# A change to a kernel

A Trainium2 kernel in raw Bass. Each change is traced through the code before it is run; then its result is given, and at the end why.

## The inputs

From the reference program:

~~~python
D_MODEL = 2048
BATCH = 1
SEQ = 256
DEPTH = 1
ATTN_WIDTH = D_MODEL // 2
ATTN_HEAD_DIM = 128
N_ATTN_HEADS = ATTN_WIDTH // ATTN_HEAD_DIM
SSM_WIDTH = D_MODEL - ATTN_WIDTH
SSM_HEAD_DIM = 64
N_SSM_HEADS = SSM_WIDTH // SSM_HEAD_DIM
N_SSM_GROUPS = 2
SSM_HEADS_PER_GROUP = N_SSM_HEADS // N_SSM_GROUPS
D_STATE = 128
SSM_CONV = 4
SSM_CHUNK = 256
SSM_CONV_CH = SSM_WIDTH + 2 * N_SSM_GROUPS * D_STATE
MOBA_BLOCK = 256
MOBA_TOPK = 3
MOBA_Q_CHUNK = 32
REL_BUCKETS = 32
REL_MAX_DIST = 128
FFN_DIM = 5632
FFN_CONV = 3
IN_COLS = 3 * ATTN_WIDTH + 2 * SSM_WIDTH + 2 * N_SSM_GROUPS * D_STATE + N_SSM_HEADS
EPS = 1e-6
D_MIX = D_MODEL
D_RWKV = D_MIX // 2
RWKV_HEAD = 64
RWKV_HEADS = D_RWKV // RWKV_HEAD
D_POOL = D_MIX - D_RWKV
POOL_WINDOWS = (2, 4, 8, 16)
N_POOL_GROUPS = len(POOL_WINDOWS)
POOL_GROUP = D_POOL // N_POOL_GROUPS
DECAY_LORA = max(32, int(round(1.8 * D_RWKV ** 0.5 / 32)) * 32)
AAA_LORA = max(32, int(round(1.8 * D_RWKV ** 0.5 / 32)) * 32)
def setup_inputs(seed=0):
    out = dict(first_inputs(seed))
    for name, value in second_inputs(seed + 1).items():
        if name != "x":
            out[name + "_2"] = value
    return out
def setup_inputs(seed=0):
    import zlib
    import numpy as np
    out = dict(_drawn_inputs(seed))
    spreads = {}
    factors = {'b_ada': 3.378,
     'norm_mix_g': 2.854,
     'attn_norm_g': 4.889,
     'conv_ssm_b': 8.0,
     'd_skip': 21.514,
     'ssm_norm_g': 4.38,
     'norm_ffn_g': 3.214,
     'conv_ffn_b': 8.0,
     'b_ada_2': 3.534,
     'w2_2': 2.808,
     'a0_2': 5.474,
     'ln_x_w_2': 5.15,
     'ln_x_b_2': 33.223,
     'pool_b_2': 21.428,
     'conv_b_2': 8.0,
     'pool_scale_2': 3.737,
     'norm2_g_2': 3.203}
    for name, (base, spread) in spreads.items():
        noise = np.random.default_rng([zlib.crc32(name.encode()), seed]).standard_normal(out[name].shape)
        drawn = base * np.exp(spread * noise) if base else spread * noise
        out[name] = jnp.asarray(drawn.astype(out[name].dtype))
    for name, factor in factors.items():
        out[name] = (out[name] * factor).astype(out[name].dtype)
    return out
~~~

## The kernel

This version passes the check below. Parts that the changes do not touch are left out, as marked.

~~~python
from contextlib import ExitStack
import numpy as np
import concourse.bass as bass
from concourse import mybir
F32 = mybir.dt.float32
F32R = mybir.dt.float32r
ALU = mybir.AluOpType
ACT = mybir.ActivationFunctionType
AX_X = mybir.AxisListType.X
P = 128
D = 2048
T = 256
KT = D // P
WIDTH = 1024
# ... lines 15 to 17 left out
EPS = 1e-6
# ... lines 19 to 27 left out
LN2 = float(np.log(2.0))
# ... lines 29 to 35 stand in the diff
C_LORA, C_POOL, C_RKV, OUT2, UP2A, UP2B = 36, 38, 42, 54, 70, 82
# ... lines 37 to 40 left out
U_OUT1 = U_IN1 + 32
# ... lines 42 to 53 left out
UNITS = U_DN2B + 2 * FFN_B - 2
# ... lines 55 to 58 left out
def slot_of(i, u0):
    return (u0 + i) % 4
# ... lines 61 to 71 left out
NPAR = _n
# ... lines 73 to 122 left out
def build_program(nc, a, out):
    with ExitStack() as ctx:
        def sem(name):
            return ctx.enter_context(nc.semaphore(name))
        def sb(stack, name, shape, dt=F32):
            return stack.enter_context(nc.sbuf_tensor(name, shape, dt))
        with ExitStack() as under:
            w_lo = sb(under, "w_lo", [P, 4, UNIT], F32R)
# ... lines 131 to 133 left out
        w_hi = sb(ctx, "w_hi", [P, 4, UNIT], F32R)
        ada_raw = sb(ctx, "ada_raw", [P, 2, D])
        ada_c = sb(ctx, "ada_c", [P, D])
# ... lines 137 to 141 left out
        with ExitStack() as under:
            kept_lo = sb(under, "kept_lo", [P, 2, UNIT], F32R)
        with ExitStack() as under:
            kept_raw = sb(under, "kept_raw", [P, 2, UNIT])
# ... lines 146 to 149 left out
        with ExitStack() as under:
            sb(under, "before_kept_hi", [P, KT, T])
            kept_hi = sb(under, "kept_hi", [P, 2, UNIT], F32R)
# ... lines 153 to 158 left out
        h_both = sb(ctx, "h_both", [P, 2, KT, T], F32R)
        h_hi, h_lo = h_both[:, 0], h_both[:, 1]
        par = sb(ctx, "par", [P, NPAR])
# ... lines 162 to 167 stand in the diff
            scan_m = sb(under, "scan_m", [P, T])
# ... lines 169 to 171 left out
        rstd = sb(ctx, "rstd", [P, 2, T])
        tmp = sb(ctx, "tmp", [P, 4, T])
        ps = ctx.enter_context(nc.psum_tensor("ps", [P, 8, 512], F32))
# ... lines 175 to 184 left out
        with ExitStack() as s:
# ... lines 186 to 196 left out
            with ExitStack() as t:
                bias = [sb(t, "bias", [P, 4, T]), bias_b]
# ... lines 199 to 242 left out
        cs_rows = nc.dram_tensor("cs_rows", [SSM_HEADS, T], F32, kind="Internal")
        scratch = nc.dram_tensor("bias_rows", [HEADS, 384], F32, kind="Internal")
# ... lines 245 to 247 left out
        par_in, c_in, c2_in, x_in, relb_in = sem("par_in"), sem("c_in"), sem("c2_in"), sem("x_in"), sem("relb_in")
        hi_ready, lo_ready = sem("hi_ready"), sem("lo_ready")
        units_used = sem("units_used")
        act_evac, dve_evac = sem("act_evac"), sem("dve_evac")
        ada_done, c_ready = sem("ada_done"), sem("c_ready")
        first_loaded = [sem(f"first_loaded{i}") for i in range(4)]
        dve_step = sem("dve_step")
        sq_ready, sq_used, var_ready, root_ready, rstd_ready = (
            sem("sq_ready"), sem("sq_used"), sem("var_ready"), sem("root_ready"), sem("rstd_ready"))
        n_t, n_full, n_hi, n_lo = sem("n_t"), sem("n_full"), sem("n_hi"), sem("n_lo")
# ... lines 258 to 275 left out
        def S(name):
            if name not in made:
                made[name] = sem(name)
            return made[name]
        SCORE_BANK = (4, 5, 6, 7, 1, 2, 3, 4)
# ... lines 281 to 286 stand in the diff
            return conv_y[:].rearrange("p a b t -> p (a b t)")[:, 2 * T * (k % 4):2 * T * (k % 4) + n * T]
# ... lines 288 to 296 left out
        def bank(b, a0=0, a1=T):
            return ps[:, b, a0:a1]
        def chunk_runs(eng, c0, c1, e0, body):
            n = (c1 - c0) // 2
            if n >= 2:
                with eng.Fori(0, n) as i:
                    body(i * 2 + c0, (e0 + c0) % 2)
                    body(i * 2 + (c0 + 1), (e0 + c0 + 1) % 2)
                c0 += 2 * n
            for c in range(c0, c1):
                body(c, (e0 + c) % 2)
# ... lines 308 to 312 left out
        def _(sp):
            def load_w(u, slot, first=False):
                if not first:
                    sp.wait_ge(units_used, u - 1)
                src = a["w_stream"][bass.ds(u, 1)].rearrange("a p n -> p (a n)")
                sp.dma_start(w_raw[:, slot], src).then_inc(w_loaded[slot], 16)
# ... lines 319 to 327 left out
            def load_first_ada(q):
                if q >= 4:
# ... lines 330 to 339 stand in the diff
                if k >= 8:
                    sp.wait_ge(units_used, U_QK + k - 5)
# ... lines 342 to 355 stand in the diff
            sp.dma_start(ident[:], a["consts"][:, CCOL["ident"]:CCOL["ident"] + P]).then_inc(con_in, 16)
            sp.dma_start(tri[:], a["consts"][:, CCOL["tri"]:CCOL["tri"] + T]).then_inc(con_in, 16)
            sp.dma_start(relb[:], a["rel_bias"]).then_inc(relb_in, 16)
            units(KT, U_OUT1)
# ... lines 360 to 363 left out
            sp.wait_ge(units_used, U_OUT1 + 2)
            for q in range(4):
                src = bass.AP(tensor=cs_rows, offset=4 * q * T, ap=[[0, P], [T, 4], [1, T]])
                sp.dma_start(cs_b[:, 4 * q:4 * q + 4], src).then_inc(side_loaded[q], 16)
# ... lines 368 to 371 left out
            for b in range(2):
# ... lines 373 to 376 left out
                src = bass.AP(tensor=scratch, offset=b * 4 * 384, ap=[[1, P], [384, 4], [1, T]])
# ... lines 378 to 384 stand in the diff
            load_kept("mid", 1)
            units(U_DN1B + 12, U_LORA + 4)
            sp.wait_ge(n_lo, N_H2 + 4)
            sp.dma_start(recip[:].rearrange("p a t -> p (a t)"), a["consts"][:, CCOL["recip"]:CCOL["recip"] + 1024]).then_inc(pool_in, 16)
            def load_lora_wa(i):
                src = a["lora_wa"][2 * i:2 * i + 2].rearrange("a p n -> p a n")
                sp.dma_start(lora_wa[:], src).then_inc(lora_wa_in, 16)
            def load_lora_g(i):
                src = a["lora_g"][2 * i:2 * i + 2].rearrange("a p k n -> p a k n")
                sp.dma_start(lora_g[:], src).then_inc(lora_g_in, 16)
            load_lora_g(0)
            sp.wait_ge(n_lo, N_POOL)
# ... lines 397 to 621 left out
        @block.tensor
# ... lines 623 to 635 stand in the diff
                return mm(o, lo, r_hi, start=False, stop=last, **kw)
            def wide(b, hi, lo, k, first, both=h_both, big=h_hi):
# ... lines 638 to 640 left out
            def chunk(u0, e0, n0, kind, n_all=UNITS, i0=0, added=None):
                def body(c, par_):
                    pe.wait_ge(act_evac, c + (e0 + 1))
                    pe.wait_ge(dve_evac, c + (e0 + 1))
                    for i in range(i0, 4):
                        pe.wait_ge(lo_ready, 4 * c + (u0 + i + 1))
                        pe.wait_ge(n_lo, min(n0 + (16 if kind == "tile" else 4 * i + 4), n_all))
                        w_h, w_l = w_hi[:, slot_of(i, u0)], w_lo[:, slot_of(i, u0)]
                        if kind == "tile":
                            for k in range(KT):
                                w = slice(k * P, k * P + P)
                                last = three(bank(4 * par_ + i), w_h[:, w], w_l[:, w], h_hi[:, k], h_lo[:, k],
                                             k == 0, k == KT - 1)
                        elif kind == "wide" and added is not None and i == 0:
                            for j in range(4):
                                pe.wait_ge(down_out, 16 * added + 8 + j + 1)
                                for k in range(4):
                                    w = slice(k * 512 + j * P, k * 512 + j * P + P)
                                    last = wide(4 * par_ + j, w_h[:, w], w_l[:, w], k, k == 0)
                        elif kind == "wide":
                            for j in range(4):
                                for kk in range(4):
                                    k = 4 * i + kk
                                    w = slice(kk * 512 + j * P, kk * 512 + j * P + P)
                                    last = wide(4 * par_ + j, w_h[:, w], w_l[:, w], k, k == 0)
                        elif kind == "cols":
                            for j in range(4):
                                for kk in range(4):
                                    k = 4 * i + kk
                                    w = slice(kk * 512 + j * P, kk * 512 + j * P + P)
                                    last = three(bank(4 * par_ + j), w_h[:, w], w_l[:, w], h_hi[:, k],
                                                 h_lo[:, k], k == 0, k == KT - 1)
                        else:
                            for kk in range(4):
                                k = 4 * i + kk
                                w = slice(kk * 512, kk * 512 + 512)
                                for j in range(2):
                                    o, t = ps[:, 4 * par_ + j, :], slice(j * P, j * P + P)
                                    mm(o, h_hi[:, k, t], w_h[:, w], start=k == 0, stop=False)
                                    mm(o, h_lo[:, k, t], w_h[:, w], start=False, stop=False)
                                    last = mm(o, h_hi[:, k, t], w_l[:, w], start=False, stop=k == KT - 1)
                        last.then_inc(units_used, 1)
                return body
            def down(d, u0, hc0, e_next, n, name=None):
# ... lines 685 to 691 stand in the diff
                def tile(b, w_h, w_l, f0, first):
                    for f in range(2):
                        w = slice(f * 1024 + b * P, f * 1024 + b * P + P)
                        last = wide(b, w_h[:, w], w_l[:, w], f0 + f, first and f == 0, hid_both, hid_hi)
                    return last
                for half in range(2):
                    pe.wait_ge(act_evac, e_next + 1 + half)
                    pe.wait_ge(dve_evac, e_next + 1 + half)
                    for q in range(2):
                        pe.wait_ge(hid_lo_s, hc0 + q + 1)
                        w_h, w_l = weights(q)
                        for b in banks[4 * half:4 * half + 4]:
                            last = tile(b, w_h, w_l, 2 * q, q == 0)
                        if half:
                            last.then_inc(units_used, 1)
                for q in range(2, n):
# ... lines 708 to 711 left out
                    w_h, w_l = weights(q)
# ... lines 713 to 745 left out
            def opens(n):
                pe.wait_ge(act_evac, n + 1)
                pe.wait_ge(dve_evac, n + 1)
            def pair(u, n, k0, first, n0=None, ks=(0, 8)):
# ... lines 750 to 752 left out
                w_h, w_l = w_hi[:, u % 4], w_lo[:, u % 4]
# ... lines 754 to 760 left out
                if ks[1] == 8:
                    last.then_inc(units_used, 1)
            def lora_tile(i):
                u = U_LORA + i
                pe.wait_ge(lo_ready, u + 1)
                w_h, w_l = w_hi[:, u % 4], w_lo[:, u % 4]
                o = ps[:, (C_LORA + i // 2) % 2, (i % 2) * T:(i % 2) * T + T]
                for k in range(KT):
                    if i == 0:
                        pe.wait_ge(n_lo, N_H2 + k + 1)
                    w = slice(k * P, k * P + P)
# ... lines 772 to 777 stand in the diff
                pe.wait_ge(n_full, k + 1)
# ... lines 779 to 782 left out
                last.then_inc(units_used, 1)
# ... lines 784 to 786 left out
            pe.wait_ge(act_evac, OUT1 + 2)
            pe.wait_ge(dve_evac, OUT1 + 2)
# ... lines 789 to 815 left out
                scores(h)
# ... lines 817 to 828 stand in the diff
                last.then_inc(S("probs_turned"), 1)
            for b in range(2):
                pe.wait_ge(S("prob_t"), b + 1)
                for i in range(4):
                    h, o = 4 * b + i, 4 - 4 * b + i
                    mm(ps[:, o, 0:T], v_tok[:, 0, h * P:h * P + P], prob_t[b][:, i, 0:T], start=True, stop=False)
# ... lines 835 to 842 stand in the diff
            chunk_runs(pe, 0, FFN_A, UP1A, chunk(U_UP1A, UP1A, N_F1, "wide"))
            down(0, U_DN1A, 0, UP1B, 2 * FFN_A)
            chunk(U_UP1B, UP1B, N_F1, "wide", added=0)(0, UP1B % 2)
# ... lines 846 to 888 left out
        def wkv_act(act, A, hi_unit, evac, i):
# ... lines 890 to 897 left out
            for s, g, b in both:
# ... lines 899 to 904 stand in the diff
            act.wait_ge(dve_evac, rkv_chunk(i, 2)[0] + 3)
            if i == 3:
                act.nop().then_inc(act_evac, 16)
            for s, g, b in both:
                nc.scalar.copy(ar[s][:, 0], rkv_tile(i, 2, s)).then_inc(S("vc"), 1)
            hi_unit(units[2])
            for s, g, b in both:
                act.wait_ge(S("v_turned"), g + 1)
                nc.scalar.copy(tok[s][:, 2], ps[:, b + 2, T:512].rearrange("p (b t) -> p b t", b=2)).then_inc(S("v_tok"), 1)
# ... lines 914 to 916 left out
            for s, g, b in both:
                act.wait_ge(S("kk_floor"), g + 1)
                A(wtmp[s][:, 3], wtmp[s][:, 3], ACT.Ln, scale=float(2 ** LN_SHIFT)).then_inc(S("kk_ln"), 1)
# ... lines 920 to 974 left out
        def _(act):
            A = nc.scalar.activation
            act.nop().then_inc(act_evac, 2)
            def hi(c, i, u0):
# ... lines 979 to 982 left out
                act.wait_ge(units_used, 4 * c + (u0 + i - 1))
                nc.scalar.copy(w_hi[:, slot], w_raw[:, slot]).then_inc(hi_ready, 1)
            def hi_unit(u):
                act.wait_ge(w_loaded[u % 4], 16 * (u // 4 + 1))
                if u >= 4:
                    act.wait_ge(units_used, u - 1)
                nc.scalar.copy(w_hi[:, u % 4], w_raw[:, u % 4]).then_inc(hi_ready, 1)
            def chunk_done(c, u0):
                act.wait_ge(units_used, 4 * c + (u0 + 4 + 2))
            def stat(s, tiles, dst_free):
                act.wait_ge(n_lo, dst_free)
                for k, src in enumerate(tiles):
                    q = sq_base[s] + k
# ... lines 996 to 1004 stand in the diff
                    A(h_hi[:, dst + k], tmp[:, (n0 + k) % 4], ACT.Identity, bias=shifts[k]).then_inc(n_hi, 1)
# ... lines 1006 to 1025 left out
            def stream(u0, e0, c0, c1, evac, u_next):
                hi(c0, 2, u0)
                hi(c0, 3, u0)
                chunk_runs(act, c0 + 1, c1, e0, up_body(u0, evac))
                up_end(c1 - 1, (e0 + c1 - 1) % 2, evac, u_next)
            def none(c, par_):
# ... lines 1032 to 1042 stand in the diff
                if k >= 8:
                    act.wait_ge(units_used, U_QK + k - 5)
                    act.wait_ge(n_lo, N_H1 + k - 7)
                A(h_full(k), tmp[:, k % 4], ACT.Identity, bias=mod[:, SHIFT_M + k:SHIFT_M + k + 1]).then_inc(n_full, 1)
                act.wait_ge(n_full, k + 1)
                nc.scalar.copy(h_hi[:, k], h_full(k)).then_inc(n_hi, 1)
            hi_unit(U_QK + KT)
            act.wait_ge(units_used, U_QK + KT + 2)
# ... lines 1051 to 1053 left out
            def in1_evac(c, par_):
# ... lines 1055 to 1058 left out
                elif c < 4:
                    for i in range(4):
                        j = 4 * (c - 1) + i
                        last = A(xbc[:, j], bank(4 * par_ + i), ACT.Identity, bias=pcol("ssm_cb", j),
                                 scale=pcol("ssm_cw", 4 * j + 3))
# ... lines 1064 to 1067 left out
                else:
                    o = 512 * (c - 6)
                    nc.scalar.copy(v_tok[:, 0, o:o + 512], ps[:, 4 * par_, :]).then_inc(act_evac, 1)
            def in1_silu(c, par_):
                if 1 <= c < 4:
                    act.wait_ge(dve_evac, c + (IN1 + 3))
                    A(xbc[:, 4 * (c - 1):4 * c], xbc[:, 4 * (c - 1):4 * c], ACT.Silu).then_inc(S("xbc_silu"), 1)
            for c in range(1, 8):
# ... lines 1076 to 1080 left out
                hi(c, 3, U_IN1)
# ... lines 1082 to 1088 stand in the diff
            hi(0, 1, U_OUT1)
            def decay_diff(h):
# ... lines 1091 to 1094 left out
                for t in range(2):
# ... lines 1096 to 1101 stand in the diff
                if h + 1 < SSM_HEADS:
                    decay_diff(h + 1)
                act.wait_ge(S("decay_diff"), h + 1)
                A(lm[:, h % 4], lm[:, h % 4], ACT.Exp, scale=-1.0).then_inc(S("decay"), 1)
# ... lines 1106 to 1115 left out
            def scaled(b):
                act.wait_ge(S("att_r"), b + 1)
                for q, (o, n) in enumerate(((0, T), (T, P))):
                    for i in range(4):
                        last = A(logit[b][:, i, o:o + n], logit[b][:, i, o:o + n], ACT.Identity, bias=pcol("zero"),
                                 scale=att_r[b][:, 4 * q + i:4 * q + i + 1])
                last.then_inc(S("probs"), 1)
            def turned(b):
                act.wait_ge(S("probs_turned"), b + 1)
                nc.scalar.copy(prob_t[b][:], ps[:, 4 - 4 * b:8 - 4 * b, 0:384]).then_inc(S("prob_t"), 1)
            def attended(b):
                act.wait_ge(S("pv"), b + 1)
# ... lines 1128 to 1135 stand in the diff
            norm(N_SSM, HT, zero[:4])
            turned(1)
            attended(0)
            norm(N_SSM + 4, HT + 4, zero[:4])
# ... lines 1140 to 1146 stand in the diff
                    chunk_done(c, u0)
                    nc.scalar.copy(tmp[:], ps[:, 4 * par_:4 * par_ + 4, T:512]).then_inc(act_evac, 1)
                def taps(c, par_):
                    act.wait_ge(dve_evac, c + (e0 + 3))
                    for i in range(4):
                        o = 16 * c + 4 * i + 16 * (hc0 % (FFN_A + FFN_B))
                        last = A(conv_y[:, par_, i], tmp[:, i], ACT.Identity, bias=pc(par_name, o + 3),
                                 scale=pc(par_name, o + 2))
                    last.then_inc(S("conv_open"), 1)
                def silu(c, par_):
                    act.wait_ge(S("conv_done"), c + (hc0 + 1))
                    A(silu_g[:], conv_y[:, par_, 0:2], ACT.Silu).then_inc(hid_silu, 1)
                def upper(c, par_):
                    act.wait_ge(hid_prod, c + (hc0 + 1))
# ... lines 1161 to 1168 stand in the diff
                    act.wait_ge(S(name + "_sum"), max(k - 4, 1))
                dst, j = squares(k, n), 8 * (k // 8) + b
                last = A(dst[:, 0:T], x[:, j], ACT.Square)
# ... lines 1172 to 1202 left out
            for c in range(1, 4):
# ... lines 1204 to 1206 left out
                act.nop().then_inc(act_evac, 1)
                hi(c, 2, U_OUT1)
                hi(c, 3, U_OUT1)
            for k in (0, 4, 8):
                act.wait_ge(dve_evac, OUT1 + 3 + k // 4)
                A(mix_sq[:, k:k + 4], x[:, k:k + 4], ACT.Square).then_inc(S("mix_sq"), 1)
            hi(0, 0, U_UP1A)
            hi(0, 1, U_UP1A)
            chunk_done(3, U_OUT1)
# ... lines 1216 to 1223 stand in the diff
            hi(0, 3, U_UP1A)
            chunk_runs(act, 1, 9, UP1A, up_body(U_UP1A, ev))
            act.wait_ge(c2_in, 16)
            A(ada_c[:], ada_c[:], ACT.Silu).then_inc(c_ready, 1)
            chunk_runs(act, 9, 12, UP1A, up_body(U_UP1A, ev))
            up_end(11, (UP1A + 11) % 2, ev, U_DN1A)
# ... lines 1230 to 1237 stand in the diff
                act.wait_ge(units_used, U_LORA + tiles[-1] + 3)
                for i in tiles:
                    dst, n = ((wa_in[:], P), (g_in[:, 0], P), (g_in[0:32, 1], 32))[i]
                    last = A(dst, ps[0:n, c % 2, (i % 2) * T:(i % 2) * T + T], ACT.Identity, scale=mu1[0:n, 24 + i:25 + i])
                last.then_inc(act_evac, 1)
            def pool_evac(j):
                g, c = 3 - j, C_POOL + j
                act.wait_ge(units_used, U_POOL + 2 * j + 4)
                nc.scalar.copy(u_pool[:, 2 * g:2 * g + 2].rearrange("p a t -> p (a t)"), ps[:, c % 2, :]).then_inc(act_evac, 1)
            def rkv_evac(i, n):
                c, u = rkv_chunk(i, n)
                act.wait_ge(units_used, u + 4)
# ... lines 1250 to 1261 left out
            A(wa_in[0:64, :], wa_in[0:64, :], ACT.Tanh).then_inc(S("lora_act"), 1)
            A(g_in[:, 0], g_in[:, 0], ACT.Sigmoid).then_inc(S("lora_act"), 1)
            A(g_in[0:32, 1], g_in[0:32, 1], ACT.Sigmoid).then_inc(S("lora_act"), 1)
# ... lines 1265 to 1271 left out
            for n in range(3):
                hi_unit(U_RKV + 2 * n + 2)
                hi_unit(U_RKV + 2 * n + 3)
# ... lines 1275 to 1280 stand in the diff
                hi_unit(U_OUT2 + 10 + j)
                act.wait_ge(dve_evac, OUT2 + 8 + j + 3)
                for k in (2 * j, 2 * j + 1):
# ... lines 1284 to 1296 stand in the diff
            both = groups(i)
# ... lines 1298 to 1308 left out
            for s, g, b in both:
                ts(KK[s], rkv_tile(i, 1, s), pcol("k_k", g), None, ALU.mult).then_inc(S("kk"), 1)
# ... lines 1311 to 1453 left out
        def _(dve):
            V = nc.vector
            stt, ts, tt = V.scalar_tensor_tensor, V.tensor_scalar, V.tensor_tensor
# ... lines 1457 to 1464 left out
            def lo_unit(u):
                dve.wait_ge(hi_ready, u + 1)
                tt(w_lo[:, u % 4], w_raw[:, u % 4], w_hi[:, u % 4].bitcast(F32), ALU.subtract).then_inc(lo_ready, 1)
            def chunk_done(c, u0):
                dve.wait_ge(units_used, 4 * c + (u0 + 4 + 2))
# ... lines 1470 to 1477 left out
                ada_sum(first_pair(q), first_raw[:, q % 4])
# ... lines 1479 to 1490 stand in the diff
                    dve.wait_ge(n_lo, n0 + k0)
                    for k in range(k0, k0 + 4):
                        stt(out=tmp[:, (n0 + k) % 4], in0=src[k], scalar=gains[k], in1=rstd[:, s % 2], op0=ALU.mult,
                            op1=ALU.mult).then_inc(n_t, 1)
                    for k in range(k0, k0 + 4):
                        dve.wait_ge(n_hi, n0 + k + 1)
                        stt(out=h_lo[:, dst + k], in0=tmp[:, (n0 + k) % 4], scalar=shifts[k],
                            in1=h_hi[:, dst + k].bitcast(F32), op0=ALU.add, op1=ALU.subtract).then_inc(n_lo, 1)
# ... lines 1499 to 1555 left out
            def none(c, par_):
# ... lines 1557 to 1562 stand in the diff
            def rest(k):
                dve.wait_ge(n_hi, N_H1 + k + 1)
# ... lines 1565 to 1571 stand in the diff
                    first_ada(2 * k)
                    first_ada(2 * k + 1)
                dve.wait_ge(ada_done, 2 * k + 2)
                m, g = slice(SHIFT_M + k, SHIFT_M + k + 1), slice(k, k + 1)
# ... lines 1576 to 1581 left out
                stt(out=tmp[:, k % 4], in0=x[:, k], scalar=gain[:, g], in1=rstd[:, 0], op0=ALU.mult,
                    op1=ALU.mult).then_inc(n_t, 1)
# ... lines 1584 to 1589 stand in the diff
            for e in range(2):
                V.tensor_copy(qk[:, 8 * e + 4:8 * e + 8].rearrange("p (b a) t -> p b (a t)", b=2),
# ... lines 1592 to 1696 left out
            def logits(b):
# ... lines 1698 to 1708 left out
                V.tensor_reduce(att_m[b][:, 0:4], logit[b][:, :, 0:T], AX_X, ALU.max)
                steps.link(V.tensor_reduce(att_m[b][:, 4:8], logit[b][:, :, T:384], AX_X, ALU.max))
                ts(att_m[b][:], att_m[b][:], -1.0, None, ALU.mult).then_inc(S("logits"), 1)
            def inverse_sums(b):
# ... lines 1713 to 1721 stand in the diff
            inverse_sums(1)
            inverse(1)
            inverse(2)
            norm(N_SSM, 1, [xbc[:, k] for k in range(4)], [pcol("ssm_g", k) for k in range(4)], zero, HT)
# ... lines 1726 to 1732 stand in the diff
                def f(c, par_):
                    chunk_done(c, u0)
                    for i in range(4):
                        last = stt(out=at(x, 4 * c + i), in0=bank(4 * par_ + i), scalar=col(mod, 4 * c + (gate0 + i)),
# ... lines 1737 to 1739 left out
            def hidden(e0, hc0, par_name):
                def add(c, par_):
                    dve.wait_ge(act_evac, c + (e0 + 3))
                    tt(tmp[:], ps[:, 4 * par_:4 * par_ + 4, 0:T], tmp[:], ALU.add).then_inc(dve_evac, 1)
# ... lines 1744 to 1773 left out
            def add_square(name, n, k):
                dve.wait_ge(S(name + "_sq"), k + 1)
                if k > 1:
# ... lines 1777 to 1784 stand in the diff
                for q in range(4, n - 2 if name is not None else n):
# ... lines 1786 to 1826 left out
            V.tensor_reduce(mix_sum[:], mix_sq[:].rearrange("p k t -> p t k"), AX_X, ALU.add).then_inc(S("mix_sum"), 1)
# ... lines 1828 to 1834 stand in the diff
            ev = hidden(UP1A, 0, "fcw")
# ... lines 1836 to 1888 left out
            def pool_group(j):
# ... lines 1890 to 1893 left out
                src, dst = u_pool, pool_t
                for m in range(g + 1):
# ... lines 1896 to 1898 left out
                    src, dst = dst, (pool_t2 if dst is pool_t else pool_t)
# ... lines 1900 to 1958 left out
            dve.nop().then_inc(S("wk_free"), 2)
# ... lines 1960 to 1966 left out
            for j in range(8):
                lo_unit(U_OUT2 + 10 + j)
# ... lines 1969 to 1975 stand in the diff
            ev = hidden(UP2A, FFN_A + FFN_B, "fcw2")
            stream(U_UP2A, UP2A, 0, 8, ev, 176, 2)
            chunk_runs(dve, 8, 12, UP2A, plain_body(U_UP2A, ev))
            finish(11, UP2A, ev, U_DN2A)
            mod_bias(MODS + GATE_F, KT)
# ... lines 1981 to 1988 stand in the diff
                    op1=ALU.mult).then_inc(x_ready, 1)
        @block.gpsimd
        def _(pool):
# ... lines 1992 to 2002 left out
            def load_ada(pair, slot):
                pool.wait_ge(ada_done, pair - 1)
                src = a["ada_stream"][bass.ds(pair, 1)].rearrange("a p n -> p (a n)")
# ... lines 2006 to 2017 left out
def _units(w):
    k, n = w.shape
    return w.reshape(k // 512, 4, P, n // 512, 512).transpose(3, 0, 2, 1, 4).reshape(-1, P, UNIT)
# ... lines 2021 to 2034 left out
def lay_out(i):
    w_in, w_in2 = i["w_in"][0], i["w_in_2"][0]
# ... lines 2037 to 2039 left out
    def ffn(up, dn, order):
        u = _units(up[:, order])
        d_a, d_b = _down_units(dn[:2 * FFN_A * P]), _down_units(dn[2 * FFN_A * P:])
# ... lines 2043 to 2049 stand in the diff
              + [_pair_units(w_in2[:, 1024 * n + 256 * j:1024 * n + 256 * j + 256]) for j in range(4) for n in range(3)]
              + [_pair_units(i["w_out_2"][0][WIDTH:]), _pair_units(i["w_out_2"][0][:WIDTH])]
# ... lines 2052 to 2056 left out
    par = np.zeros((P, NPAR), np.float32)
# ... lines 2058 to 2103 left out
~~~

## The check

Each version is built for the chip and then run in the instruction-level simulator with its race detector on. The run must end, and the outputs must be finite and agree with the reference within bounds. A version can fail by a data race, a semaphore race, a deadlock, NaN or inf, wrong values, a read of memory that it has not written, or a refusal by the build. The simulator fills memory that was never written with NaN and refuses most reads of bytes that still belong to an earlier tile. The race detector takes semaphore waits and drains, with what follows from them, as order. Queue order serves between TensorE's matmuls and transposes, except in the row-tile case below; on another engine it does not order a compute instruction's write after an earlier compute instruction's read, whatever the distance. It also counts as data races, when nothing orders them, two engines on one PSUM bank and 32-partition quadrant, reads included; two matmuls from different row tiles of one tiling mode into one bank and quadrant; and two Pool instructions in which different Q7 cores both read or both write the same 16 partitions, the cores being counted from each operand's start partition. A wait on an engine's compute instruction covers its earlier compute instructions. Most reads of SBUF or PSUM bytes last written under another tensor's name are refused, padding included.

## Change 1, to the kernel above

~~~diff
--- before.py
+++ after.py
@@ -29,7 +29,8 @@
 ADA_FIRST = 32
 WKV_ADA = 170
 FFN_A, FFN_B = 12, 10
-AHEAD = 4
+AHEAD = 2
+PAR_FIRST = 2 * 6 * KT + KT
 HEAD_ADA = (2, 6, 10, 14)
 UNIT = 2048
 IN1, OUT1, UP1A, UP1B = 2, 10, 14, 26
@@ -162,6 +163,7 @@
         mod = sb(ctx, "mod", [P, 2 * MODS])
         gain = sb(ctx, "gain", [P, KT])
         half_shift = sb(ctx, "half_shift", [P, 1])
+        eps = sb(ctx, "eps", [P, 1])
         ident = sb(ctx, "ident", [P, P])
         ones = sb(ctx, "ones", [P, P])
         with ExitStack() as under:
@@ -281,6 +283,7 @@
         STATS = [16, 4, 4, 8, 4, 0, 0, 16, 0]
         sq_base = [sum(STATS[:i]) for i in range(len(STATS) + 1)]
         N_H1, N_SSM, N_ATT, N_F1, N_H2, N_POOL, N_RWKV, N_F2 = 0, 16, 24, 32, 48, 64, 72, 80
+        KEPT_ROUND = {"mid": 0, "end": 1}
         def first_pair(q):
             return (SHIFT_M, SCALE_M)[q % 2] + q // 2
         def squares(k, n):
@@ -330,10 +333,10 @@
                     sp.wait_ge(ada_done, q - 3)
                 src = a["ada_stream"][first_pair(q)]
                 sp.dma_start(first_raw[:, q % 4], src).then_inc(first_loaded[q % 4], 16)
-            sp.dma_start(ada_c[:], a["c"].partition_broadcast(P)).then_inc(c_in, 16)
+            sp.dma_start(ada_c[0:1], a["c"]).then_inc(c_in, 16)
             sp.dma_start(ones[:], a["consts"][:, CCOL["ones"]:CCOL["ones"] + P]).then_inc(con_in, 16)
             sp.dma_start(x[:], a["x_t"]).then_inc(x_in, 16)
-            sp.dma_start(par[:], a["params"]).then_inc(par_in, 16)
+            sp.dma_start(par[:, 0:PAR_FIRST], a["params"][:, 0:PAR_FIRST]).then_inc(par_in, 16)
             for q in range(4):
                 load_first_ada(q)
             def load_plain(k):
@@ -342,14 +345,12 @@
                 dst, loaded, _ = plain_unit(k)
                 sp.dma_start(dst, a["w_stream"][U_QK + k]).then_inc(loaded, 16)
             load_plain(0)
-            for q in range(4, 2 * AHEAD):
-                load_first_ada(q)
-            for k in range(1, AHEAD):
-                load_plain(k)
             for k in range(AHEAD, KT):
                 load_first_ada(2 * k)
                 load_first_ada(2 * k + 1)
-                load_plain(k)
+                load_plain(k - 1)
+            load_plain(KT - 1)
+            sp.dma_start(par[:, PAR_FIRST:NPAR], a["params"][:, PAR_FIRST:NPAR]).then_inc(par_in, 16)
             sp.wait_ge(units_used, U_QK + KT - 2)
             for s in range(4):
                 sp.nop().then_inc(w_loaded[s], 32)
@@ -378,7 +379,7 @@
                 sp.dma_start(bias[b][:], src).then_inc(bias_in[b], 16)
             def load_kept(name, k):
                 src = a["w_stream"][U_KEPT[name] + k]
-                sp.dma_start(kept_raw[:, k], src).then_inc(S(f"{name}_kept_in{k}"), 16)
+                sp.dma_start(kept_raw[:, k], src).then_inc(S(f"kept_in{k}"), 16)
             units(U_OUT1 + 4, U_DN1B + 8)
             load_kept("mid", 0)
             units(U_DN1B + 8, U_DN1B + 12)
@@ -623,13 +624,13 @@
         def _(pe):
             mm = nc.tensor.matmul
             pe.nop().then_inc(units_used, 2)
-            def stat(s, tiles=None, b=0, more=False):
-                if s:
-                    pe.wait_ge(var_ready, s)
+            def stat(s, tiles=None, b=0, more=False, t0=0):
+                if s and t0 == 0:
+                    pe.wait_ge(root_ready, s)
                 for k in tiles or range(STATS[s]):
                     q = sq_base[s] + k
                     pe.wait_ge(sq_ready, q + 1)
-                    mm(bank(b), ones[:], tmp[:, q % 4], start=k == 0 and not more, stop=k == STATS[s] - 1).then_inc(sq_used, 1)
+                    mm(bank(b, t0, t0 + T), ones[:], tmp[:, q % 4], start=k == 0 and not more, stop=k == STATS[s] - 1).then_inc(sq_used, 1)
             def three(o, hi, lo, r_hi, r_lo, first, last, **kw):
                 mm(o, hi, r_hi, start=first, stop=False, **kw)
                 mm(o, hi, r_lo, start=False, stop=False, **kw)
@@ -685,7 +686,7 @@
                 banks, per = down_banks(e_next), n // 2
                 def weights(q):
                     if name is not None and q >= n - 2:
-                        pe.wait_ge(S(name + "_kept_lo"), q - n + 3)
+                        pe.wait_ge(S("kept_lo"), 2 * KEPT_ROUND[name] + q - n + 3)
                         return kept_hi[:, q - n + 2], kept_lo[:, q - n + 2]
                     pe.wait_ge(lo_ready, u0 + q + 1)
                     return w_hi[:, slot_of(q, u0)], w_lo[:, slot_of(q, u0)]
@@ -772,6 +773,10 @@
                     last = three(o, w_h[:, w], w_l[:, w], h_hi[:, k], h_lo[:, k], k == 0, k == KT - 1)
                 last.then_inc(units_used, 1)
             pe.wait_ge(con_in, 16)
+            pe.wait_ge(c_in, 16)
+            for b in range(4):
+                last = mm(ps[:, 4 + b, :], ones[0:1, :], ada_c[0:1, 512 * b:512 * b + 512], start=True, stop=True)
+            last.then_inc(S("c_spread"), 1)
             stat(0)
             for k in range(KT):
                 w_f, loaded, count = plain_unit(k)
@@ -817,12 +822,12 @@
             stat(1)
             pe.wait_ge(S("scores_read"), 1)
             scores(7)
-            stat(2)
+            stat(2, t0=T)
             pe.wait_ge(S("scores_read"), 2)
             for b in range(2):
                 pe.wait_ge(S("probs"), b + 1)
                 if b:
-                    pe.wait_ge(var_ready, 3)
+                    pe.wait_ge(root_ready, 3)
                 for i in range(4):
                     for j, src in enumerate((256, 0, 128)):
                         last = nc.tensor.transpose(ps[:, 4 - 4 * b + i, j * P:j * P + P], logit[b][:, i, src:src + P], ident[:])
@@ -835,8 +840,19 @@
                     last = mm(ps[:, o, P:T], v_tok[:, 1, h * P:h * P + P], prob_t[b][:, i, T:384], start=False, stop=True)
                 last.then_inc(S("pv"), 1)
             pe.wait_ge(S("att_out"), 2)
-            stat(3)
-            chunk_runs(pe, 0, 4, OUT1, chunk(U_OUT1, OUT1, N_ATT, "cols", N_F1))
+            stat(3, b=7)
+            opens(OUT1)
+            for i in range(4):
+                pe.wait_ge(lo_ready, U_OUT1 + i + 1)
+                pe.wait_ge(n_lo, N_SSM + 4 * i + 4)
+                w_h, w_l = w_hi[:, slot_of(i, U_OUT1)], w_lo[:, slot_of(i, U_OUT1)]
+                for j in range(4):
+                    for kk in range(4):
+                        k, w = 4 * ((i + 2) % 4) + kk, slice(kk * 512 + j * P, kk * 512 + j * P + P)
+                        last = three(bank(j), w_h[:, w], w_l[:, w], h_hi[:, k], h_lo[:, k], i == 0 and kk == 0,
+                                     i == 3 and kk == 3)
+                last.then_inc(units_used, 1)
+            chunk_runs(pe, 1, 4, OUT1, chunk(U_OUT1, OUT1, N_ATT, "cols", N_F1))
             pe.wait_ge(S("mix_sum"), 1)
             mm(bank(0), ones[:], mix_sum[:], start=True, stop=False)
             stat(4, more=True)
@@ -899,6 +915,7 @@
                 act.wait_ge(S("lora_mm"), g + 1)
                 A(wk[s][:, 0], ps[:, b, 0:T], ACT.Sigmoid, bias=pcol("w0", g))
                 A(wk[s][:, 2], ps[:, b + 1, 0:T], ACT.Sigmoid, bias=pcol("a0", g)).then_inc(S("gates"), 1)
+            nc.scalar.preload_act_table_set("natural_log_exp_and_others")
             for s, g, b in both:
                 act.wait_ge(S("kk"), g + 1)
                 A(wtmp[s][:, 3], wk[s][:, 3], ACT.Square).then_inc(S("kk_sq"), 1)
@@ -996,9 +1013,17 @@
                     if q >= 4:
                         act.wait_ge(sq_used, q - 3)
                     A(tmp[:, q % 4], src, ACT.Square).then_inc(sq_ready, 1)
+            def ln_exp():
+                nc.scalar.preload_act_table_set("natural_log_exp_and_others")
+            def power(s):
+                act.wait_ge(root_ready, s + 1)
+                A(rstd[:, s % 2], rstd[:, s % 2], ACT.Exp, scale=-0.5).then_inc(rstd_ready, 1)
             def root(s):
-                act.wait_ge(var_ready, s + 1)
-                A(rstd[:, s % 2], rstd[:, s % 2], ACT.Sqrt).then_inc(root_ready, 1)
+                act.wait_ge(var_ready, s - 4)
+                A(rstd[:, s % 2], rstd[:, s % 2], ACT.Ln).then_inc(root_ready, 1)
+            def bank_root(s, width, src):
+                act.wait_ge(sq_used, sq_base[s + 1])
+                A(rstd[:, s % 2], src, ACT.Ln, bias=eps[:, 0:1], scale=1.0 / width).then_inc(root_ready, 1)
             def norm(n0, dst, shifts):
                 for k in range(len(shifts)):
                     act.wait_ge(n_t, n0 + k + 1)
@@ -1032,11 +1057,14 @@
                 pass
             xs = [x[:, k] for k in range(KT)]
             zero = [pcol("zero")] * KT
-            act.wait_ge(c_in, 16)
-            A(ada_c[:], ada_c[:], ACT.Silu).then_inc(c_ready, 1)
+            act.wait_ge(S("c_spread"), 1)
+            A(ada_c[:].rearrange("p (b n) -> p b n", b=4), ps[:, 4:8, :], ACT.Silu).then_inc(c_ready, 1)
             act.wait_ge(x_in, 16)
+            ln_exp()
             stat(0, xs, 0)
-            root(0)
+            act.wait_ge(S("eps_set"), 1)
+            bank_root(0, D, bank(0))
+            power(0)
             act.nop().then_inc(hi_ready, KT)
             for k in range(KT):
                 act.wait_ge(n_t, N_H1 + k + 1)
@@ -1082,7 +1110,7 @@
                 if c == 3:
                     act.wait_ge(S("dt_in"), 1)
                     A(sp_w[:, 1], sp_w[:, 1], ACT.Exp).then_inc(S("dt_exp"), 1)
-                    act.wait_ge(par_in, 16)
+                    act.wait_ge(par_in, 32)
                     A(sp_w[:, 4, 0:1], pcol("a_log", rows=16), ACT.Exp).then_inc(S("dt_exp"), 1)
             hi(0, 0, U_OUT1)
             in1_evac(7, 1)
@@ -1096,6 +1124,7 @@
                     last = A(lm[:, h % 4, 256 * t:256 + 128 * t], cs_b[:, h, 128 * t:T], ACT.Relu,
                              bias=dt_tok[:, 2 + t, h:h + 1], scale=-1.0)
                 last.then_inc(S("decay_diff"), 1)
+            ln_exp()
             act.wait_ge(S("dt_tok"), 1)
             decay_diff(0)
             for h in range(SSM_HEADS):
@@ -1128,8 +1157,11 @@
                 nc.scalar.copy(qk[:, 4 * b:4 * b + 4], ps[:, 4 - 4 * b:8 - 4 * b, 0:T]).then_inc(S("att_out"), 1)
             exps(0)
             exps(1)
+            act.wait_ge(sq_used, sq_base[3])
             for g in range(2):
-                root(1 + g)
+                bank_root(1 + g, 512, bank(0, T * g, T * g + T))
+            for g in range(2):
+                power(1 + g)
             scaled(0)
             scaled(1)
             turned(0)
@@ -1140,7 +1172,8 @@
             attended(1)
             act.wait_ge(S("att_out"), 2)
             stat(3, [qk[:, k] for k in range(HT)], N_ATT)
-            root(3)
+            bank_root(3, WIDTH, bank(7))
+            power(3)
             norm(N_ATT, 0, zero[:8])
             def hidden(e0, u0, hc0, par_name):
                 def small(c, par_):
@@ -1161,8 +1194,8 @@
                     nc.scalar.copy(hid_hi[:, bass.ds(2 * c, 2)], prod[:]).then_inc(hid_hi_s, 1)
                 return (small, taps, silu, upper)
             def hi_kept(name, k):
-                act.wait_ge(S(f"{name}_kept_in{k}"), 16)
-                nc.scalar.copy(kept_hi[:, k], kept_raw[:, k]).then_inc(S(name + "_kept_hi"), 1)
+                act.wait_ge(S(f"kept_in{k}"), 16 * KEPT_ROUND[name] + 16)
+                nc.scalar.copy(kept_hi[:, k], kept_raw[:, k]).then_inc(S("kept_hi"), 1)
             def down_squares(d, name, n, k, b):
                 act.wait_ge(down_out, 16 * d + k + 1)
                 if k >= 4:
@@ -1216,8 +1249,10 @@
             act.nop().then_inc(act_evac, 1)
             act.wait_ge(n_lo, N_F1)
             act.wait_ge(dve_evac, UP1A + 2)
+            ln_exp()
             stat(4, xs[12:16], N_F1)
-            root(4)
+            bank_root(4, D, bank(0))
+            power(4)
             norm(N_F1, 0, [mod[:, SHIFT_F + k:SHIFT_F + k + 1] for k in range(KT)])
             ev = hidden(UP1A, U_UP1A, 0, "fcw")
             hi(0, 2, U_UP1A)
@@ -1230,8 +1265,11 @@
             down(0, U_DN1A, 2 * FFN_A, UP1B, U_UP1B)
             stream(U_UP1B, UP1B, 0, FFN_B, hidden(UP1B, U_UP1B, FFN_A, "fcw"), U_DN1B)
             down(1, U_DN1B, 2 * FFN_B, C_LORA, U_LORA, "mid", 2)
+            ln_exp()
             root(5)
+            power(5)
             root(6)
+            power(6)
             shifts = [mod[:, MODS + SHIFT_M + k:MODS + SHIFT_M + k + 1] for k in range(KT)]
             norm(N_H2, 0, shifts)
             def lora_evac(tiles, c):
@@ -1275,6 +1313,7 @@
                 rkv_evac(0, n)
             for i in range(HT // 2):
                 wkv_act(act, A, hi_unit, rkv_evac, i)
+            ln_exp()
             for j in (7, 8, 9):
                 hi_unit(U_OUT2 + j)
             for j in range(8):
@@ -1284,13 +1323,17 @@
                     q = sq_base[7] + k
                     act.wait_ge(sq_used, q - 3)
                     A(tmp[:, q % 4], xs[k], ACT.Square).then_inc(sq_ready, 1)
-            root(7)
+            bank_root(7, D, bank(7))
+            power(7)
             norm(N_F2, 0, [mod[:, MODS + SHIFT_F + k:MODS + SHIFT_F + k + 1] for k in range(KT)])
             stream(U_UP2A, UP2A, 0, FFN_A, hidden(UP2A, U_UP2A, FFN_A + FFN_B, "fcw2"), U_DN2A)
             down(2, U_DN2A, 2 * FFN_A, UP2B, U_UP2B)
             stream(U_UP2B, UP2B, 0, FFN_B, hidden(UP2B, U_UP2B, 2 * FFN_A + FFN_B, "fcw2"), U_DN2B)
             down(3, U_DN2B, 2 * FFN_B, UP2B + FFN_B, None, "end", 1)
-            root(8)
+            ln_exp()
+            act.wait_ge(S("norm_sums"), 2)
+            A(rstd[:, 0], bank(0), ACT.Ln, bias=eps[:, 0:1], scale=1.0 / D).then_inc(root_ready, 1)
+            power(8)
         def wkv_dve(dve, steps, lo_unit, evac, add_half, i):
             V = nc.vector
             stt, ts, tt = V.scalar_tensor_tensor, V.tensor_scalar, V.tensor_tensor
@@ -1479,12 +1522,7 @@
             def mod_bias(m0, n):
                 dve.wait_ge(ada_done, m0 + n)
                 steps.link(tt(mod[:, m0:m0 + n], mod[:, m0:m0 + n], pcol("b_ada", m0, n), ALU.add))
-            def var(s, width, b=0):
-                dve.wait_ge(sq_used, sq_base[s + 1])
-                ts(rstd[:, s % 2], bank(b), 1.0 / width, EPS, ALU.mult, ALU.add).then_inc(var_ready, 1)
             def inverse(s):
-                dve.wait_ge(root_ready, s + 1)
-                V.reciprocal(rstd[:, s % 2], rstd[:, s % 2]).then_inc(rstd_ready, 1)
                 dve.wait_ge(rstd_ready, s + 1)
             def norm(n0, s, src, gains, shifts, dst):
                 for k0 in range(0, len(src), 4):
@@ -1557,6 +1595,7 @@
                 pass
             xs = [x[:, k] for k in range(KT)]
             zero = [pcol("zero")] * KT
+            V.memset(eps[:], EPS).then_inc(S("eps_set"), 1)
             dve.wait_ge(c_ready, 1)
             dve.wait_ge(par_in, 16)
             steps.link(ts(gain[:], pcol("b_ada", SCALE_M, KT), 1.0, None, ALU.add))
@@ -1565,7 +1604,6 @@
                 tt(h_lo[:, k], h_full(k), h_hi[:, k].bitcast(F32), ALU.subtract).then_inc(n_lo, 1)
             for q in range(2 * AHEAD):
                 first_ada(q)
-            var(0, D)
             inverse(0)
             for k in range(KT):
                 if k >= AHEAD:
@@ -1584,6 +1622,7 @@
                 if k:
                     rest(k - 1)
             rest(KT - 1)
+            dve.wait_ge(par_in, 32)
             dve.nop().then_inc(lo_ready, KT)
             lo(0, FIRST_IN1, U_IN1)
             dve.wait_ge(units_used, U_QK + KT + 2)
@@ -1713,9 +1752,7 @@
                 dve.wait_ge(S("exps"), b + 1)
                 V.reciprocal(att_r[b][:], att_s[b][:]).then_inc(S("att_r"), 1)
             logits(0)
-            var(1, 512)
             logits(1)
-            var(2, 512)
             next_ada()
             inverse_sums(0)
             next_ada()
@@ -1726,7 +1763,6 @@
             norm(N_SSM + 4, 2, [xbc[:, 4 + k] for k in range(4)], [pcol("ssm_g", 4 + k) for k in range(4)], zero, HT + 4)
             next_ada(2)
             assert pair == 64
-            var(3, WIDTH)
             inverse(3)
             norm(N_ATT, 3, [qk[:, k] for k in range(HT)], [pcol("attn_g", k) for k in range(HT)], zero, 0)
             def add_to_x(u0, gate0):
@@ -1777,8 +1813,8 @@
                     dve.wait_ge(S(name + "_sum"), k - 1)
                 tt(square_sum(n), square_sum(n) if k > 1 else squares(0, n), squares(k, n), ALU.add).then_inc(S(name + "_sum"), 1)
             def lo_kept(name, k):
-                dve.wait_ge(S(name + "_kept_hi"), k + 1)
-                tt(kept_lo[:, k], kept_raw[:, k], kept_hi[:, k].bitcast(F32), ALU.subtract).then_inc(S(name + "_kept_lo"), 1)
+                dve.wait_ge(S("kept_hi"), 2 * KEPT_ROUND[name] + k + 1)
+                tt(kept_lo[:, k], kept_raw[:, k], kept_hi[:, k].bitcast(F32), ALU.subtract).then_inc(S("kept_lo"), 1)
             def down(d, u0, n, gate0, p0, products, e_next, u_next=None, name=None, joint=0):
                 banks, per = down_banks(e_next), n // 2
                 pair = p0
@@ -1828,7 +1864,6 @@
             add_to_x(U_OUT1, GATE_M)[0](3, (OUT1 + 3) % 2)
             dve.wait_ge(dve_evac, UP1A + 2)
             gains = gains_of(SCALE_F, "ffn_g")
-            var(4, D)
             lo_unit(U_UP1A + 1)
             inverse(4)
             norm(N_F1, 4, xs, gains, [mod[:, SHIFT_F + k:SHIFT_F + k + 1] for k in range(KT)], 0)
@@ -1969,7 +2004,6 @@
                 add_half(8 + j)
                 if j < 6:
                     one_ada(WKV_ADA + j)
-            var(7, D, 7)
             inverse(7)
             norm(N_F2, 7, xs, gains_of(MODS + SCALE_F, "ffn_g2"),
                  [mod[:, MODS + SHIFT_F + k:MODS + SHIFT_F + k + 1] for k in range(KT)], 0)
@@ -1981,8 +2015,6 @@
             down(2, U_DN2A, 2 * FFN_A, MODS + GATE_F, 0, {}, UP2B, U_UP2B)
             stream(U_UP2B, UP2B, 0, FFN_B, hidden(UP2B, 2 * FFN_A + FFN_B, "fcw2"), 0, 0, U_DN2B)
             down(3, U_DN2B, 2 * FFN_B, MODS + GATE_F, 0, {}, UP2B + FFN_B, None, "end", 1)
-            dve.wait_ge(S("norm_sums"), 2)
-            ts(rstd[:, 0], bank(0), 1.0 / D, EPS, ALU.mult, ALU.add).then_inc(var_ready, 1)
             inverse(8)
             for k in range(KT):
                 stt(out=x[:, k], in0=x[:, k], scalar=pcol("final_g2", k), in1=rstd[:, 0], op0=ALU.mult,
@@ -2043,7 +2075,8 @@
         kept.append(d_b[-2:])
         return [u[:4 * FFN_A], d_a, u[4 * FFN_A:], d_b[:-2]]
     stream = ([w_in[:, :2048].reshape(KT, P, D), _tile_units(w_in[:, 5632:])[:4 - FIRST_IN1], _units(w_in[:, 3072:4096]),
-               _units(w_in[:, 5120:5632]), _units(w_in[:, 4096:5120]), _units(w_in[:, 2048:3072]), _units(i["w_out"][0])]
+               _units(w_in[:, 5120:5632]), _units(w_in[:, 4096:5120]), _units(w_in[:, 2048:3072]),
+               _units(i["w_out"][0])[[2, 3, 0, 1] + list(range(4, 16))]]
               + ffn(i["w_up"][0], i["w_down"][0], g_first)
               + [_tile_units(w_in2[:, 3072:3360])[:LORA_TILES]]
               + [_pair_units(w_in2[:, 3360 + 256 * g:3616 + 256 * g]) for g in (3, 2, 1, 0)]
~~~

### Trace

1. Hunks in order.
 - `AHEAD` 4→2; new `PAR_FIRST` = 2·6·16+16 = 208.
 - New `eps` [P,1]; `KEPT_ROUND`.
 - SP: `c` goes to one row of `ada_c`; `par` arrives in two DMAs on `par_in`; the first loads are reordered.
 - Kept units: `kept_in{k}`, `kept_hi`, `kept_lo` replace per-name semaphores.
 - PE `stat`: waits on `root_ready`, column offset `t0`; four K=1 matmuls into banks 4-7 (`c_spread`); `stat(2)` in columns T..2T of bank 0; `stat(3)` in bank 7; OUT1 chunk 0 written out with rotated k.
 - ACT: table preloads; `bank_root`, `root`, `power` (Ln, then Exp) take over DVE's `var` and reciprocal; `par_in` 32.
 - DVE: `var` removed, `eps` memset, `par_in` 32.
 - Host: `w_out` units 0..3 reordered to 2,3,0,1.

2. The `c` path. PE waits `con_in` 16 and `c_in` 16, then runs `mm(ps[:, 4 + b, :], ones[0:1, :], ada_c[0:1, 512 * b:...])`: K=1, M=128, N=512 fp32, one bank each for banks 4..7, 1·c exactly. The operands are F32 SBUF and start at partition 0. ACT waits `c_spread` 1 and reads `ps[:, 4:8, :]` as [P,4,512], writing `ada_c`. That write follows PE's read through the same wait, and the last matmul covers the earlier three. Does a later PE write to banks 4-7 meet the Silu? `stat(0)` is in bank 0; the plain units wait `n_full, k + 1`, an ACT increment after the Silu. The K=1 and full-height matmuls in those banks are separated by that wait too. The shape of `a["c"]` stands in left-out lines; [1, D] is the reference's natural shape and fits `ada_c[0:1]`, but no printed line proves it.

3. SP order with AHEAD=2. It loads ada 0..3, plain 0, then for k=2: ada 4, 5, plain 1; k=9: ada 18, 19, plain 8; k=15: ada 30, 31, plain 14; then plain 15. Pairs 0..31 and units 0..15 each appear once. Can it lock? Ada 2k+3, ahead of plain k, waits `ada_done` 2k, so DVE must have passed `first_ada(2k-1)`, in its step k-1. That step's `rest(k-2)` needs ACT step k-2, which for large k waits `units_used` ≥ (k-2)-5; with the starting 2 that is unit k-10 complete, loaded long before. Plain 8 waits `units_used` 3, unit 0. For k=2, ada 4 needs `ada_done` 1, given by DVE's first four. No cycle.

4. Split `par`. Can `par_in` 16 be met by a mixture of both DMAs? The second is issued after ada 31, which waits `ada_done` 28; DVE produces `ada_done` only after its own `dve.wait_ge(par_in, 16)`. So the first has landed in full and the increments cannot mix. Who reads columns 208 and up early? DVE waits 32 before its `lo_ready` nop. ACT reads `pcol("ssm_cb", j)` for chunks 1..3, the first two before its own wait of 32 at loop step c=3. Each evacuation follows IN1 units, which PE takes only after `lo_ready`, and DVE gives that after 32; the order follows through the chain. Column order is left out; 208 equals `b_ada` (192) plus one 16-column gain, which the first loop needs.

5. Norm 0. DVE sets `eps` and increments `eps_set`; ACT waits it. `bank_root(0)` waits `sq_used` 16 and reads bank 0; `power(0)` waits `root_ready` 1. DVE's `inverse(0)` waits `rstd_ready` 1. DVE lost its `sq_used` wait, which also protected `tmp` from PE's reads; `rstd_ready` follows ACT's identical wait, so the protection remains. exp(-0.5·ln(v/D+eps)) is the reciprocal root.

6. Norms 1 and 2. `stat(1)` waits `root_ready` 1 and fills bank 0 columns 0..T; `stat(2, t0=T)` has no such wait and its start flag clears the bank's bits. The Trainium skill's PSUM page says only bits are cleared, data staying, and group 1 is already finished, so its sum survives. Can ACT read bank 0 while `stat(2)` writes it? `act.wait_ge(sq_used, sq_base[3])` is 24, after both groups. ACT's squares 20..23 need at most `sq_used` 20, available from `stat(1)`, so nothing locks. `SCORE_BANK` omits bank 0. Transposes for b=1 use banks 0-3 and wait `root_ready` 3, given by the second read.
 `bank_root(2)` overwrites `rstd[:, 0]`, last read by DVE's norm 0: ACT waited all 16 `n_t`. `bank_root(3)` and `(4)` are covered the same way by the N_SSM norms' `n_t` waits.

7. OUT1 chunk 0. `att_out` 2 frees all eight attention banks; `stat(3, b=7)` then takes bank 7. `opens(OUT1)` matches chunk c=0's waits. i=0 waits `n_lo` 20 and uses k=8..11; i=1, 24, k=12..15; i=2, 28, k=0..3; i=3, 32, k=4..7. The N_SSM norms write tiles 8..15 and N_ATT writes 0..7, so these agree. Weight order 2,3,0,1 matches `(i + 2) % 4`; start is at i=0, kk=0 per bank. The remaining runs are c=1 (banks 4-7), 2 and 3, parities 1,0,1. Does c=1 hit bank 7 under ACT's read? PE passed `n_lo` 28, which needs `power(3)`, after that read. Closed.

8. Norm 4: `stat(4, more=True)` waits `root_ready` 4, and `bank_root(4)` waits `sq_used` 36 = 16+4+4+8+4. UP1A's write to bank 0 waits `n_lo` 36, after the rstd. Norm 7: `sq_used` 52, bank 7; UP2A's chunks wait on N_F2's `n_lo`. Both are ordered.

9. `var_ready`. The surviving producers are norms 5 and 6, in left-out lines; `root(5)` waits 1 and `root(6)` 2. With 0..4, 7 and 8 removed, these counts are right. `root_ready` runs 1..5, then 6, 7, 8, 9; `power(8)` waits 9. The final read of bank 0 carries the `norm_sums` 2 wait to ACT, and DVE inherits it through `rstd_ready` 9.

10. Kept semaphores: "mid" gives `kept_in` 16, `kept_hi` and `kept_lo` 1,2; "end" gives 32 and 3,4. PE waits 1,2 then 3,4, as produced. Could the end DMA's increments meet mid's wait of 16? Reloading `kept_raw` must follow mid's readers, whose completion lies beyond that wait; the SP line itself is left out.

11. Table preloads add no memory access. Wrong functions under a loaded set give garbage, by the skill's ScalarE page, but it also says the back end places a load before each activation that needs one. `eps` holds 4 bytes per partition.

12. No printed fault remains. The riskiest new access is ACT's read of bank 0 for norms 1 and 2 beside PE; it is closed by `act.wait_ge(sq_used, sq_base[3])` and `pe.wait_ge(root_ready, 3)`. Residual doubt lies in the unseen shape of `a["c"]`, the `par` layout and the unseen norm 5 and 6 code. The forecast is a pass.

Verdict before the run: it passes the check (chance of passing: 77 in 100).

### Result

The version passed the check.

## Why change 1 passed

A near version failed with a data race:

~~~text
PsumBankConflict: PSUM bank conflict (core 0): Activation READ(ps) and the earlier PE WRITE(ps) both use PSUM bank 0, partitions 0-31, and nothing orders them: the earlier instruction is PE instruction #1556 and engine Activation is only synchronized with PE instructions through #1552.
Prior Instruction I-1852 :  PE Matmult wait:S[sq_ready]>=24 out=[dt.float32@ps_set+256:[[4096, 128], [1, 256]]] in=[dt.float32@tmp_set+768:[[1024, 128], [1, 256]], dt.float32@ones_set:[[128, 128], [1, 128]]] start_tensor_calc=False stop_tensor_calc=True tile_size=(128, 128) tile_position=(0, 0)  update:S[sq_used]++1
[cut]
~~~

From that version to this one:

~~~diff
--- before.py
+++ after.py
@@ -627,5 +627,5 @@
             def stat(s, tiles=None, b=0, more=False, t0=0):
                 if s and t0 == 0:
-                    pe.wait_ge(var_ready, s)
+                    pe.wait_ge(root_ready, s)
                 for k in tiles or range(STATS[s]):
                     q = sq_base[s] + k
@@ -828,5 +828,5 @@
                 pe.wait_ge(S("probs"), b + 1)
                 if b:
-                    pe.wait_ge(var_ready, 3)
+                    pe.wait_ge(root_ready, 3)
                 for i in range(4):
                     for j, src in enumerate((256, 0, 128)):
@@ -1020,10 +1020,9 @@
                 A(rstd[:, s % 2], rstd[:, s % 2], ACT.Exp, scale=-0.5).then_inc(rstd_ready, 1)
             def root(s):
-                act.wait_ge(var_ready, s + 1)
+                act.wait_ge(var_ready, s - 4)
                 A(rstd[:, s % 2], rstd[:, s % 2], ACT.Ln).then_inc(root_ready, 1)
             def bank_root(s, width, src):
                 act.wait_ge(sq_used, sq_base[s + 1])
                 A(rstd[:, s % 2], src, ACT.Ln, bias=eps[:, 0:1], scale=1.0 / width).then_inc(root_ready, 1)
-                act.nop().then_inc(var_ready, 1)
             def norm(n0, dst, shifts):
                 for k in range(len(shifts)):
@@ -1159,4 +1158,5 @@
             exps(0)
             exps(1)
+            act.wait_ge(sq_used, sq_base[3])
             for g in range(2):
                 bank_root(1 + g, 512, bank(0, T * g, T * g + T))
~~~

The riskiest point is bank 0, which now holds two norm sums side by side: `stat(1)` in columns 0 to T and `stat(2, t0=T)` in columns T to 2T. The second carries no `root_ready` wait, because `if s and t0 == 0` skips it, so PE may still be writing when ACT reads the first half.

`bank_root(1, ...)` alone waits `sq_base[2]` = 16+4 = 20, which covers only `stat(1)`. The added `act.wait_ge(sq_used, sq_base[3])` waits 24, all of `stat(2)`, before either read. ACT's squares 20 to 23 need `sq_used` of at most 20, so the wait of 24 does not lock on them.

The near version lacks that line. The other differing lines only move PE's waits from `var_ready` to `root_ready` and renumber `var_ready`; none of them orders an ACT read of bank 0 after a PE write. The message names PE instruction #1556, waiting `sq_ready` 24 and writing `ps_set+256`: the last matmul of `stat(2)`. Activation was ordered only through #1552, four PE instructions earlier; with one instruction per matmul that is the end of `scores(7)`, just before `stat(2)`, where `sq_used` is 20. The message prints no ACT operand, but by elimination the read is that of `bank_root(1, ...)`, since `bank_root(2, ...)` itself waits 24.

The deciding rule is that two engines on one PSUM bank and 32-partition quadrant need order even at disjoint columns. The race detector applies it, and the PSUM page reports `PSUM_COLLISION` for it on trn2.

The trace in hindsight. The forecast was right. Step 6 decided it: it asked whether ACT reads bank 0 while `stat(2)` writes, and closed it with the wait of 24, the very line missing from the near version. Step 3 is loose in one place: in DVE's step k-1 `first_ada(2k-1)` comes before `rest(k-2)`, so `ada_done` 2k needs only the earlier `rest(k-3)`; its conclusion stands. Recounted: `sq_base` 16, 20, 24, 36 and 52; `n_lo` 20, 24, 28, 32 in OUT1 chunk 0; `root_ready` 1 to 9.

Steps 2, 4, 9 and 10 rested partly on left-out lines: the shape of `a["c"]`, the `par` column order, the producers for norms 5 and 6, and the SP wait before the end reload of `kept_raw`. The pass settles these for the simulator; no chip run is shown.

To carry over. When two matmul groups are packed into different columns of one PSUM bank and the wait between them is dropped, check that the other engine's first read waits for the last matmul of both groups, not only its own.
